# Mixer prologue of the hybrid block: batched K rope and K transpose, the row-scale broadcast moved into the second weave, early sink-block masks, and a shifted attention and split timetable

A Trainium2 kernel in Tile, reviewed for correctness before it was run.

## The reference

~~~python
import jax, jax.numpy as jnp
from jax import lax
import numpy as np
D_MODEL = 1024
BATCH = 1
SEQ = 512
DEPTH = 2
ATT_HEADS = 8
ATT_KV_HEADS = 2
ATT_HEAD_DIM = 64
ATT_GROUP = ATT_HEADS // ATT_KV_HEADS
WINDOW = 128
ATT_BLOCK = 128
ROPE_DIM = ATT_HEAD_DIM // 4
ROPE_THETA = 500000.0
M_HEADS = 4
M_QK_DIM = 64
M_V_DIM = 128
M_CHUNK = 64
D_FF = 4 * D_MODEL
EPS = 1e-6
ATT_Q_W = ATT_HEADS * ATT_HEAD_DIM
ATT_KV_W = ATT_KV_HEADS * ATT_HEAD_DIM
M_QK_W = M_HEADS * M_QK_DIM
M_V_W = M_HEADS * M_V_DIM
IN_WIDTHS = (ATT_Q_W, ATT_KV_W, ATT_KV_W, M_QK_W, M_QK_W, M_V_W, M_V_W, 2 * M_HEADS, 2 * D_MODEL)
D_IN = sum(IN_WIDTHS)
kernel_name = "hybrid_swa_mlstm_gated_block"
def rmsnorm(x, gain):
    x32 = x.astype(jnp.float32)
    inv = lax.rsqrt(jnp.mean(x32 * x32, axis=-1, keepdims=True) + EPS)
    return (x32 * inv).astype(x.dtype) * gain
def rope_tables(seq_len):
    pos = jnp.arange(seq_len, dtype=jnp.float32)
    inv_freq = ROPE_THETA ** (-jnp.arange(0, ROPE_DIM, 2, dtype=jnp.float32) / ROPE_DIM)
    ang = pos[:, None] * inv_freq[None, :]
    return jnp.cos(ang), jnp.sin(ang)
def partial_rope(x, cos, sin):
    half = ROPE_DIM // 2
    x1 = x[..., :half].astype(jnp.float32)
    x2 = x[..., half:ROPE_DIM].astype(jnp.float32)
    c = cos[None, :, None, :]
    s = sin[None, :, None, :]
    return jnp.concatenate([(x1 * c - x2 * s).astype(x.dtype),
                            (x2 * c + x1 * s).astype(x.dtype),
                            x[..., ROPE_DIM:]], axis=-1)
def sliding_window_attention(q, k, v, sinks):
    B, S, _, hd = q.shape
    nb = S // ATT_BLOCK
    qb = q.reshape(B, nb, ATT_BLOCK, ATT_KV_HEADS, ATT_GROUP, hd)
    def with_prev(t):
        tb = t.reshape(B, nb, ATT_BLOCK, ATT_KV_HEADS, hd)
        prev = jnp.pad(tb, ((0, 0), (1, 0), (0, 0), (0, 0), (0, 0)))[:, :-1]
        return jnp.concatenate([prev, tb], axis=2)
    kb, vb = with_prev(k), with_prev(v)
    scores = jnp.einsum('bnqhgd,bnkhd->bnhgqk', qb, kb).astype(jnp.float32) * (hd ** -0.5)
    blk = jnp.arange(nb)[:, None, None]
    qpos = blk * ATT_BLOCK + jnp.arange(ATT_BLOCK)[None, :, None]
    kpos = (blk - 1) * ATT_BLOCK + jnp.arange(2 * ATT_BLOCK)[None, None, :]
    valid = (kpos >= 0) & (kpos <= qpos) & (qpos - kpos < WINDOW)
    scores = jnp.where(valid[None, :, None, None], scores, -jnp.inf)
    sink = sinks.astype(jnp.float32).reshape(ATT_KV_HEADS, ATT_GROUP)[None, None, :, :, None, None]
    m = jnp.maximum(jnp.max(scores, axis=-1, keepdims=True), sink)
    p = jnp.exp(scores - m)
    probs = (p / (jnp.sum(p, axis=-1, keepdims=True) + jnp.exp(sink - m))).astype(v.dtype)
    out = jnp.einsum('bnhgqk,bnkhd->bnqhgd', probs, vb)
    return out.reshape(B, S, ATT_HEADS * hd)
def mlstm_chunkwise(q, k, v, i_pre, f_pre):
    f32 = jnp.float32
    B, S, H, dk = q.shape
    dv = v.shape[-1]
    L = M_CHUNK
    nc = S // L
    def chunks(t):
        return t.astype(f32).reshape(B, nc, L, H, -1).transpose(0, 1, 3, 2, 4)
    q = chunks(q) * (dk ** -0.5)
    k = chunks(k)
    v = chunks(v)
    log_f = jax.nn.log_sigmoid(f_pre.astype(f32)).reshape(B, nc, L, H).transpose(0, 1, 3, 2)
    log_i = i_pre.astype(f32).reshape(B, nc, L, H).transpose(0, 1, 3, 2)
    b = jnp.cumsum(log_f, axis=-1)
    g = b[..., -1]
    w_end = g[..., None] - b + log_i
    m_loc = jnp.max(w_end, axis=-1)
    e = jnp.exp(w_end - m_loc[..., None])
    dC = jnp.einsum('bnhlv,bnhlk->bnhvk', v * e[..., None], k)
    dn = jnp.einsum('bnhl,bnhlk->bnhk', e, k)
    def step(carry, inp):
        C, n, m = carry
        dC_c, dn_c, g_c, m_loc_c = inp
        m_new = jnp.maximum(g_c + m, m_loc_c)
        a = jnp.exp(g_c + m - m_new)
        s = jnp.exp(m_loc_c - m_new)
        C_new = a[..., None, None] * C + s[..., None, None] * dC_c
        n_new = a[..., None] * n + s[..., None] * dn_c
        return (C_new, n_new, m_new), (C, n, m)
    init = (jnp.zeros((B, H, dv, dk), f32), jnp.zeros((B, H, dk), f32), jnp.zeros((B, H), f32))
    xs = (jnp.moveaxis(dC, 1, 0), jnp.moveaxis(dn, 1, 0), jnp.moveaxis(g, 1, 0), jnp.moveaxis(m_loc, 1, 0))
    _, (C_prev, n_prev, m_prev) = lax.scan(step, init, xs)
    C_prev = jnp.moveaxis(C_prev, 0, 1)
    n_prev = jnp.moveaxis(n_prev, 0, 1)
    m_prev = jnp.moveaxis(m_prev, 0, 1)
    causal = jnp.tril(jnp.ones((L, L), dtype=bool))
    log_d = jnp.where(causal, b[..., :, None] - b[..., None, :] + log_i[..., None, :], -jnp.inf)
    log_inter = b + m_prev[..., None]
    m_t = jnp.maximum(log_inter, jnp.max(log_d, axis=-1))
    w = jnp.exp(log_d - m_t[..., None]) * jnp.einsum('bnhlk,bnhsk->bnhls', q, k)
    a_inter = jnp.exp(log_inter - m_t)
    num = jnp.einsum('bnhls,bnhsv->bnhlv', w, v) + a_inter[..., None] * jnp.einsum('bnhvk,bnhlk->bnhlv', C_prev, q)
    den = jnp.sum(w, axis=-1) + a_inter * jnp.einsum('bnhk,bnhlk->bnhl', n_prev, q)
    h = num / jnp.maximum(jnp.abs(den), jnp.exp(-m_t))[..., None]
    return h.transpose(0, 1, 3, 2, 4).reshape(B, S, H, dv)
def hybrid_layer(x, cos, sin, norm_mix, w_in, att_q_norm, att_k_norm, att_sinks, m_gate_bias,
                 m_head_norm, w_att_branch, w_m_branch, w_out, norm_ffn, w_ff1, w_ff2):
    B, S, _ = x.shape
    h = rmsnorm(x, norm_mix)
    z = h @ w_in
    splits = [int(s) for s in np.cumsum(IN_WIDTHS)[:-1]]
    q_a, k_a, v_a, q_m, k_m, v_m, o_m, if_m, gates = jnp.split(z, splits, axis=-1)
    q_a = partial_rope(rmsnorm(q_a.reshape(B, S, ATT_HEADS, ATT_HEAD_DIM), att_q_norm), cos, sin)
    k_a = partial_rope(rmsnorm(k_a.reshape(B, S, ATT_KV_HEADS, ATT_HEAD_DIM), att_k_norm), cos, sin)
    v_a = v_a.reshape(B, S, ATT_KV_HEADS, ATT_HEAD_DIM)
    att = sliding_window_attention(q_a, k_a, v_a, att_sinks)
    i_pre, f_pre = jnp.split(if_m + m_gate_bias, 2, axis=-1)
    hm = mlstm_chunkwise(q_m.reshape(B, S, M_HEADS, M_QK_DIM),
                         k_m.reshape(B, S, M_HEADS, M_QK_DIM),
                         v_m.reshape(B, S, M_HEADS, M_V_DIM), i_pre, f_pre).astype(x.dtype)
    hm = rmsnorm(hm, m_head_norm.reshape(M_HEADS, M_V_DIM)).reshape(B, S, M_V_W)
    hm = hm * jax.nn.sigmoid(o_m)
    g_a, g_m = jnp.split(gates, 2, axis=-1)
    mixed = jax.nn.sigmoid(g_a) * (att @ w_att_branch) + jax.nn.sigmoid(g_m) * (hm @ w_m_branch)
    x = x + mixed @ w_out
    u = jax.nn.relu(rmsnorm(x, norm_ffn) @ w_ff1)
    return x + (u * u) @ w_ff2
def setup_inputs(seed: int = 0) -> dict:
    key = jax.random.key(seed)
    ks = jax.random.split(key, 16)
    nrm = jax.random.normal
    f32 = jnp.float32
    x = nrm(ks[0], (BATCH, SEQ, D_MODEL), f32)
    norm_mix = 1.0 + 0.02 * nrm(ks[1], (DEPTH, D_MODEL), f32)
    w_in = nrm(ks[2], (DEPTH, D_MODEL, D_IN), f32) * D_MODEL ** -0.5
    att_q_norm = 1.0 + 0.02 * nrm(ks[3], (DEPTH, ATT_HEAD_DIM), f32)
    att_k_norm = 1.0 + 0.02 * nrm(ks[4], (DEPTH, ATT_HEAD_DIM), f32)
    att_sinks = 0.5 * nrm(ks[5], (DEPTH, ATT_HEADS), f32)
    i_bias = -1.0 + 0.1 * nrm(ks[6], (DEPTH, M_HEADS), f32)
    f_bias = 3.0 + 0.5 * nrm(ks[7], (DEPTH, M_HEADS), f32)
    m_gate_bias = jnp.concatenate([i_bias, f_bias], axis=-1)
    m_head_norm = 1.0 + 0.02 * nrm(ks[8], (DEPTH, M_V_W), f32)
    w_att_branch = nrm(ks[9], (DEPTH, ATT_Q_W, D_MODEL), f32) * ATT_Q_W ** -0.5
    w_m_branch = nrm(ks[10], (DEPTH, M_V_W, D_MODEL), f32) * M_V_W ** -0.5
    w_out = nrm(ks[11], (DEPTH, D_MODEL, D_MODEL), f32) * D_MODEL ** -0.5
    norm_ffn = 1.0 + 0.02 * nrm(ks[12], (DEPTH, D_MODEL), f32)
    w_ff1 = nrm(ks[13], (DEPTH, D_MODEL, D_FF), f32) * D_MODEL ** -0.5
    w_ff2 = nrm(ks[14], (DEPTH, D_FF, D_MODEL), f32) * D_FF ** -0.5
    return {"x": x, "norm_mix": norm_mix, "w_in": w_in, "att_q_norm": att_q_norm,
            "att_k_norm": att_k_norm, "att_sinks": att_sinks, "m_gate_bias": m_gate_bias,
            "m_head_norm": m_head_norm, "w_att_branch": w_att_branch, "w_m_branch": w_m_branch,
            "w_out": w_out, "norm_ffn": norm_ffn, "w_ff1": w_ff1, "w_ff2": w_ff2}
def reference(x, norm_mix, w_in, att_q_norm, att_k_norm, att_sinks, m_gate_bias, m_head_norm,
              w_att_branch, w_m_branch, w_out, norm_ffn, w_ff1, w_ff2):
    cos, sin = rope_tables(x.shape[1])
    for layer in range(DEPTH):
        x = hybrid_layer(x, cos, sin, norm_mix[layer], w_in[layer], att_q_norm[layer],
                         att_k_norm[layer], att_sinks[layer], m_gate_bias[layer],
                         m_head_norm[layer], w_att_branch[layer], w_m_branch[layer],
                         w_out[layer], norm_ffn[layer], w_ff1[layer], w_ff2[layer])
    return x
_drawn_inputs = setup_inputs
def setup_inputs(seed=0):
    import zlib
    import numpy as np
    out = dict(_drawn_inputs(seed))
    spreads = {}
    factors = {'norm_mix': 3.077,
     'att_q_norm': 8.0,
     'att_k_norm': 8.0,
     'att_sinks': 33.714,
     'm_head_norm': 7.728}
    for name, (base, spread) in spreads.items():
        noise = np.random.default_rng([zlib.crc32(name.encode()), seed]).standard_normal(out[name].shape)
        drawn = base * np.exp(spread * noise) if base else spread * noise
        out[name] = __import__('jax').numpy.asarray(drawn.astype(out[name].dtype))
    for name, factor in factors.items():
        out[name] = (out[name] * factor).astype(out[name].dtype)
    return out
~~~

## The kernel before

This version passed the check below.

Parts that the change does not touch are left out, as marked.

~~~python
from contextlib import ExitStack
import concourse.bass as bass
import concourse.tile as tile
from concourse import mybir
from concourse._compat import with_exitstack
from concourse.masks import make_identity
F32 = mybir.dt.float32
F32R = mybir.dt.float32r
BF16 = mybir.dt.bfloat16
I32 = mybir.dt.int32
AF = mybir.ActivationFunctionType
ALU = mybir.AluOpType
AX = mybir.AxisListType
P = 128
T = 512
NB = T // P
D = 1024
KT = D // P
DFF = 4096
DEPTH = 2
EPS = 1e-6
HQ, HKV, HD = 8, 2, 64
MH, MQK, MV = 4, 64, 128
ROPE = 16
C_Q, C_K, C_V, C_QM, C_VM, C_OM, C_IF, C_G = 0, 512, 640, 768, 1280, 1792, 2304, 2312
NEG = -1.0e30
LATE_FIRST = [4, 5, 6, 7, 0, 1, 2, 3]
SPL = 5
LN_EXP = "natural_log_exp_and_others"
@with_exitstack
def hybrid_kernel(ctx, tc, x, norm_mix, w_in, att_q_norm, att_k_norm, att_sinks, m_gate_bias,
# ... lines 32 to 42 left out
    const = ctx.enter_context(tc.tile_pool(name="const", bufs=1))
    small = ctx.enter_context(tc.tile_pool(name="small", bufs=3))
    inp = ctx.enter_context(tc.tile_pool(name="inp", bufs=1))
    psum = ctx.enter_context(tc.tile_pool(name="psum", bufs=1, space=bass.MemoryType.PSUM))
    paux = ctx.enter_context(tc.tile_pool(name="paux", bufs=2, space=bass.MemoryType.PSUM))
# ... lines 48 to 52 left out
    def pool(phase, name, bufs):
        now[name] = phase.enter_context(tc.tile_pool(name=name, bufs=bufs, reuse_waits="tile"))
        return now[name]
    def slot(dt=F32, shape=(P, T)):
        return now["act"].tile(list(shape), dt, tag="a", name=nm("a"))
    def temp(dt=F32):
        return now["tmp"].tile([P, T], dt, tag="t", name=nm("t"))
    turn_of = [0]
    def banks(which=None):
# ... lines 62 to 64 left out
        return [psum.tile([P, T], F32, tag=f"{which}{n}", name=nm("mm")) for n in range(2)]
    def aux(shape=(P, T)):
        return paux.tile(list(shape), F32, tag="aux", name=nm("aux"))
    def sm(shape, tag, bufs=None):
        return small.tile(list(shape), F32, tag=tag, name=nm(tag), bufs=bufs)
# ... lines 70 to 72 left out
    ident = const.tile([P, P], F32, name="ident")
    make_identity(nc, ident)
    ones = const.tile([P, P], F32, name="ones")
    gp.memset(ones, 1.0)
    tri_u = const.tile([P, P], F32, name="tri_u")
    tri_l = const.tile([P, P], F32, name="tri_l")
# ... lines 79 to 82 left out
    neg = const.tile([MH, P], F32, name="neg")
    gp.memset(neg, NEG)
    grow = const.tile([24, P], F32, name="grow")
    gcol = const.tile([P, 40], F32, name="gcol")
    def gains(row, c0):
        n = row.shape[0]
        gps = aux([P, n])
# ... lines 90 to 97 left out
    cosx = const.tile([P, NB, ROPE], F32, name="cosx")
    sinx = const.tile([P, NB, ROPE], F32, name="sinx")
    nc.gpsimd.dma_start(cosx, rope_cos.rearrange("(b p) r -> p b r", p=P))
    nc.gpsimd.dma_start(sinx, rope_sin.rearrange("(b p) r -> p b r", p=P))
    gq = const.tile([P, DEPTH, ROPE], F32, name="gq")
    gk = const.tile([P, DEPTH, ROPE], F32, name="gk")
    sinks = const.tile([P, DEPTH, HQ], F32, name="sinks")
    gbias = const.tile([P, DEPTH, 2 * MH], F32, name="gbias")
# ... lines 106 to 109 left out
    for n, (g, src, by) in enumerate(((gq, att_q_norm, HD ** -0.5), (gk, att_k_norm, 1.0))):
        ct = const.tile([P, DEPTH, NB, ROPE], F32, name=f"ct{n}")
        st = const.tile([P, DEPTH, NB, ROPE], F32, name=f"st{n}")
# ... lines 113 to 118 left out
        gc = const.tile([P, DEPTH], F32, name=f"gc{n}")
# ... lines 120 to 125 left out
    nsinks = const.tile([P, DEPTH, HQ], F32, name="nsinks")
    ve.tensor_scalar(nsinks, sinks, -1.0, None, op0=ALU.mult)
    chunks = [0]
    def chunk(src, width=T):
        with tc.high_priority():
            raw = now["wraw"].tile([P, T], F32, tag="w", name=nm("w"))
# ... lines 132 to 144 left out
            wh = now["wsp"].tile([P, T], F32R, tag="wh", name=nm("wh"))
            wl = now["wsp"].tile([P, T], F32R, tag="wl", name=nm("wl"))
# ... lines 147 to 156 left out
    last_split = [None, None]
    def split(src, scale=None, get=lambda: slot(F32R)):
        h, lo = get(), get()
        if scale is None:
# ... lines 161 to 165 left out
        return h, lo
    def mm3(ps, sh, sl, mh, ml, first, last, **kw):
        pe.matmul(ps, sh, mh, start=first, stop=False, **kw)
        pe.matmul(ps, sh, ml, start=False, stop=False, **kw)
        pe.matmul(ps, sl, mh, start=False, stop=last, **kw)
    def group_steps(acts, srcs, evac, width, mm, order=None, end_pair=False):
        order = order or list(range(len(acts)))
        n = len(order) - 2 if end_pair else len(order)
# ... lines 174 to 187 left out
    def feat_steps(acts, srcs, evac):
        def mm(ps, c, w, a, first, last):
            mm3(ps, w[0][:, c], w[1][:, c], a[0], a[1], first, last)
        return group_steps(acts, srcs, evac, T, mm)
    def tok_steps(acts, srcs, evac, width=T, order=None, end_pair=False):
        def mm(ps, c, w, a, first, last):
            mm3(ps[:, :width], a[0][:, c], a[1][:, c], w[0][:, :width], w[1][:, :width], first, last)
        return group_steps(acts, srcs, evac, width, mm, order, end_pair)
    def weave(fill, side=()):
        side = sorted(side, key=lambda e: e[0])
        at = 0.0
        for width, f in fill:
            while side and side[0][0] <= at + 1e-6:
                side.pop(0)[1]()
            f()
            at += width
        for _, f in side:
            f()
    def rsqrt(dst, v, tag):
        shape = list(v.shape)
        t = sm(shape, tag + "t", 1)
        sc.activation(t, v, AF.Ln)
        sc.activation(dst, t, AF.Exp, scale=-0.5)
        t2 = sm(shape, tag + "u", 1)
        ve.tensor_tensor(t2, dst, dst, op=ALU.mult)
        ve.tensor_tensor(t2, t2, v, op=ALU.mult)
        ve.tensor_scalar(t2, t2, -0.5, 1.5, op0=ALU.mult, op1=ALU.add)
        ve.tensor_tensor(dst, dst, t2, op=ALU.mult)
    class Norm:
        def __init__(self, gain):
            self.gain, self.acts, self.hi, self.lo, self.big = gain, [None] * KT, {}, {}, None
            self.ss = sm([P, NB, 2], "nss", 2)
        def squares(self, j):
            for b in range(NB):
                with tc.issue_after(last_split[0].ins):
                    sc.activation(junk, xtok[b // 2][j][:, b % 2, :], AF.Square, accum_out=self.ss[:, b, j:j + 1])
        def turn(self, k):
            ps = aux()
            for b in range(NB):
                pe.transpose(ps[:, b * P:(b + 1) * P], xtok[b // 2][k // 4][:, b % 2, (k % 4) * P:(k % 4 + 1) * P], ident)
            if self.big is None:
                self.big = [inp.tile([P, KT, T], F32R, tag=f"i{n}", name=nm("i")) for n in range(2)]
            to = [t[:, k, :] for t in self.big]
            self.acts[k] = split(ps, self.gain(k), get=lambda: to.pop(0))
            self.hi[k], self.lo[k] = last_split
        def steps(self, j, at, by):
            return ([(at + by * k, lambda k=k: self.turn(4 * j + k)) for k in range(4)]
                    + [(at + 4 * by, lambda: self.squares(j))])
        def inverse(self):
            v = sm([P, NB], "nv")
            ve.tensor_tensor(v, self.ss[:, :, 0], self.ss[:, :, 1], op=ALU.add)
            ve.tensor_scalar(v, v, 1.0 / D, EPS, op0=ALU.mult, op1=ALU.add)
            self.inv = sm([P, 2, NB], "ninv", 2)
            ve.reciprocal(self.inv[:, 0, :], v)
            ve.tensor_scalar(self.inv[:, 1, :], self.inv[:, 0, :], -1.0, None, op0=ALU.mult)
        def columns(self):
            v = sm([P, NB], "nv")
            ve.tensor_tensor(v, self.ss[:, :, 0], self.ss[:, :, 1], op=ALU.add)
            ve.tensor_scalar(v, v, 1.0 / D, EPS, op0=ALU.mult, op1=ALU.add)
            self.col = sm([P, NB], "ncol")
            rsqrt(self.col, v, "nr")
            return self.col
        def along(self):
            with tc.high_priority():
                dg = temp()
                for b in range(NB):
                    ve.tensor_scalar(dg[:, b * P:(b + 1) * P], ident, self.col[:, b:b + 1], None, op0=ALU.mult)
                pb = aux()
                pe.matmul(pb, ones, dg, start=True, stop=True)
                row = temp()
                sc.activation(row, pb, AF.Copy)
            return row
    junk = const.tile([P, T], BF16, name="junk")
    xtok = [[const.tile([P, 2, T], F32, name=f"x{t}_{j}") for j in range(2)] for t in range(2)]
    norm = norm0 = Norm(lambda k: g_mix(0, k))
    first_loads = []
    def load_x(k, n, t, by):
        c = k % 4 * P
        first_loads.append(by.dma_start(
            xtok[t][k // 4][:, :, c:c + n * P],
            x[0, 2 * t * P:2 * (t + 1) * P, k * P:(k + n) * P].rearrange("(i p) n -> p i n", p=P)))
    with tc.high_priority():
        load_x(0, 1, 0, nc.sync)
        nc.scalar.dma_start(grow[0:16, :], norm_mix.rearrange("l (k p) -> (l k) p", p=P))
        load_x(0, 1, 1, nc.scalar)
        load_x(1, 1, 0, nc.sync)
        load_x(1, 1, 1, nc.scalar)
        for k in range(2, KT, 2):
            for t in range(2):
                load_x(k, 2, t, nc.sync if (k, t) != (2, 1) else nc.scalar)
        warm = aux()
        for n in range(8):
            pe.matmul(warm[:, 0:P], ones, ones, start=True, stop=True)
        gains(grow[0:16, :], 0)
        norm.turn(0)
        norm.turn(1)
    nc.gpsimd.dma_start(grow[0:16, :], norm_ffn.rearrange("l (k p) -> (l k) p", p=P))
    nc.gpsimd.dma_start(grow[16:24, :], m_head_norm.rearrange("l (k p) -> (l k) p", p=P))
    half = ctx.enter_context(tc.tile_pool(name="half", bufs=1, reuse_waits="tile"))
    def halves_of(dt=F32):
        return [half.tile([P, 4, T], dt, tag=f"u{g}", name=nm("u")) for g in range(2)]
    dram = ctx.enter_context(tc.tile_pool(name="dram", bufs=1, space=bass.MemoryType.DRAM))
    SUMS = {"A": ((0, 0), (0, 1)), "D": ((0, 1), (1, 1)), "B": ((0, 0), "D"), "C": ((1, 0), "B")}
    mark = const.tile([1, 2], F32, name="mark")
    jobs, sums = [], {}
    def w2_rows(l, part, i, j, h):
        r0 = DFF // 2 * h + T * part + 2 * P * i
        return w_ff2[l, r0:r0 + 2 * P, j * T:(j + 1) * T]
    class Sums:
        def __init__(self, l, part, rows, names="ADBC"):
            self.rows = lambda i, j, h: rows(l, part, i, j, h)
            self.t = {n: dram.tile([T, T], F32, tag=nm("sum"), name=nm("sum")) for n in names}
        def to(self, n, h):
            return self.t[n][2 * P * h:2 * P * (h + 1), :]
        def of(self, b, h):
            return self.to(b, h) if b in SUMS else self.rows(*b, h)
        def copy(self, n, h):
            with tc.issue_after(last_wh[0].ins):
                nc.scalar.dma_start(self.to(n, h), self.of(SUMS[n][0], h))
        def add(self, n, h):
            m = gp.tensor_copy(mark, f32(last_wh[1][0:1, 0:2]))
            with tc.issue_after(m.ins):
                nc.gpsimd.dma_start(self.to(n, h), self.of(SUMS[n][1], h), accum_op=ALU.add, max_dma_last_dim=4 * T)
        def copies(self, names):
# ... lines 312 to 314 left out
    def plan_sums(l):
# ... lines 316 to 318 left out
        for q in p:
            names = ("D", "DABC")[q is p[3]]
            jobs.extend(q.copies(names) + q.adds(names.replace("C", "")) + [lambda: None] * 2 * (q is p[3])
                        + q.adds(names[3:]))
    def beat():
        if jobs:
            jobs.pop(0)()
    def beats(*at):
        return [(a, beat) for a in at]
    def mixer(l, norm, late, order, phase):
        W = w_in[l]
# ... lines 330 to 336 left out
        sel = mid.tile([P, MH, P], F32R, tag="sel", name=nm("sel"))
        gp.memset(f32(sel), 0.0)
        for r in (0, 32):
            gp.affine_select(out=sel[r:r + MH], in_=ones[r:r + MH, 0:1].unsqueeze(2).to_broadcast([MH, MH, P]),
                             compare_op=ALU.is_equal, fill=0.0, base=0,
                             pattern=[[-1, MH], [0, P]], channel_multiplier=1)
        cm2 = mid.tile([P, T], F32R, tag="cm2", name=nm("cm"))
        gp.memset(f32(cm2), 0.0)
        acts = norm.acts
        q_tok = [slot() for _ in range(NB)]
        kvi = mid.tile([P, NB, 264], F32, tag="kvi", name=nm("kvi"))
        row = []
        def ev_q(b, ps):
            sc.activation(q_tok[b], ps, AF.Copy, scale=norm.col[:, b:b + 1])
        def ev_kv(b, ps):
            sc.activation(kvi[:, b, :], ps, AF.Copy, scale=norm.col[:, b:b + 1])
        weave(tok_steps(acts, wcols(C_Q, 512), ev_q, order=order)
              + tok_steps(acts, lambda k: [W[k * P:(k + 1) * P, C_K:C_K + 256],
                                           W[k * P:(k + 1) * P, C_IF:C_IF + 8]], ev_kv, width=264),
              late + [(6.9, norm.columns), (10.0, lambda: row.append(norm.along()))])
        ig = sm([P, NB, MH], "ig", 1)
        fg = sm([P, NB, MH], "fg", 1)
        fa = sm([P, NB, MH], "fa", 1)
        fw = sm([P, NB, MH], "fw", 1)
        fr = sm([P, NB, MH], "fr", 1)
        fl = sm([P, NB, MH], "fl", 1)
        lf = sm([P, NB, MH], "lf", 1)
        bl = sm([P, 2, NB, MH], "bl", 1)
        gr = sm([MH, NB], "gr", 1)
        acol = sm([P, NB, MH], "acol", 1)
        bias = sm([P, NB, NB, MH], "bias", 1)
        cms = []
        mp = sm([MH, NB], "mp", 1)
        em = sm([P, NB, MH], "em", 1)
        def gating0():
            ve.tensor_tensor(ig, kvi[:, :, 256:260],
                             gbias[:, l:l + 1, 0:MH].to_broadcast([P, NB, MH]), op=ALU.add)
            ve.tensor_tensor(fg, kvi[:, :, 260:264],
                             gbias[:, l:l + 1, MH:].to_broadcast([P, NB, MH]), op=ALU.add)
            ve.scalar_tensor_tensor(fa, fg, -1.0, fg, op0=ALU.mult, op1=ALU.min)
            sc.activation(fa, fa, AF.Exp)
            ve.tensor_scalar(fw, fa, 1.0, None, op0=ALU.add)
            ve.tensor_scalar(fr, fw, -1.0, None, op0=ALU.add)
            ve.tensor_tensor(fr, fa, fr, op=ALU.subtract)
            sc.activation(fl, fw, AF.Ln)
            ve.tensor_tensor(fl, fl, fr, op=ALU.add)
            ve.scalar_tensor_tensor(lf, fg, 0.0, fl, op0=ALU.min, op1=ALU.subtract)
        def gating1():
            bps = aux([P, 3 * NB * MH])
            pe.matmul(bps[:, 0:16], tri_u, lf.rearrange("p b h -> p (b h)"), start=True, stop=True)
            pe.matmul(bps[:, 16:32], ones, lf.rearrange("p b h -> p (b h)"), start=True, stop=True)
            for b in range(NB):
                pe.matmul(bps[:MH, 32 + b:33 + b], lf[:, b, :], ones[:, 0:1], start=True, stop=True)
            ve.tensor_copy(bl.rearrange("p a b h -> p (a b h)"), bps[:, 0:32])
            ve.tensor_copy(gr, bps[:MH, 32:36])
# ... lines 392 to 396 left out
        def gating2():
            cm = temp()[:MH, :]
            cms.append(cm)
            aps = aux([MH, T])
            for b in range(NB):
                pe.transpose(aps[:, b * P:(b + 1) * P], acol[:, b, :], ident)
            ve.memset(mp, 0.0)
            for b in range(NB):
                s_ = slice(b * P, (b + 1) * P)
                ve.tensor_tensor_scan(cm[:, s_], aps[:, s_], neg, mp[:, b:b + 1],
                                      op0=ALU.max, op1=ALU.max)
# ... lines 408 to 410 left out
        def gating3():
            cm = cms[0]
            sc.activation(cm2[0:MH, :], cm, AF.Copy)
            ve.tensor_tensor(cm2[32:32 + MH, :], cm, f32(cm2[0:MH, :]), op=ALU.subtract)
            cps = aux([P, NB * MH])
            for b in range(NB):
                pe.transpose(cps[:, b * MH:(b + 1) * MH], cm[:, b * P:(b + 1) * P], ident[:MH, :MH])
            ve.tensor_tensor(em.rearrange("p b h -> p (b h)"), cps,
                             bl[:, 0].rearrange("p b h -> p (b h)"), op=ALU.add)
            sc.activation(em, em, AF.Exp, scale=-1.0)
        ssq = sm([P, NB, 10], "ssq", 1)
        for b in range(NB):
            sq = temp()
            gp.tensor_tensor(sq, q_tok[b], q_tok[b], op=ALU.mult)
            ve.tensor_reduce(ssq[:, b, 0:8], sq.rearrange("p (h d) -> p h d", d=HD), axis=AX.X, op=ALU.add)
        sqk = temp()
        gp.tensor_tensor(sqk.rearrange("p (b c) -> p b c", b=NB), kvi[:, :, 0:128], kvi[:, :, 0:128],
                         op=ALU.mult)
        ve.tensor_reduce(ssq[:, :, 8:10], sqk.rearrange("p (b h d) -> p b h d", b=NB, d=HD),
                         axis=AX.X, op=ALU.add)
        ve.tensor_scalar(ssq, ssq, 1.0 / HD, EPS, op0=ALU.mult, op1=ALU.add)
        rqk = sm([P, NB, 10], "rqk", 1)
        rsqrt(rqk, ssq, "rq")
        kT = mid.tile([P, 2, HKV, (NB + 1) * P], F32R, tag="mid10", name=nm("kT"))
        kTh, kTl = kT[:, 0], kT[:, 1]
        v2 = mid.tile([P, NB, HKV, 2, HD], F32R, tag="mid4", name=nm("v2"))
        v4 = kvi[:, :, 128:256].rearrange("p b (h d) -> p b h d", d=HD)
        sc.activation(v2[:, :, :, 0, :], v4, AF.Copy)
        ve.tensor_tensor(v2[:, :, :, 1, :], v4, f32(v2[:, :, :, 0, :]), op=ALU.subtract)
        def rope(xv, b, nh):
            r0 = 0 if nh == HQ else 8
            ct, st = tabs[nh != HQ]
            ve.tensor_tensor(xv, xv, rqk[:, b, r0:r0 + nh].unsqueeze(2).to_broadcast([P, nh, HD]), op=ALU.mult)
            t1 = sm([P, nh, ROPE], f"rp{nh}", 1)
            t2 = sm([P, nh, ROPE], f"rq{nh}", 1)
            gp.tensor_tensor(t1, xv[:, :, 0:ROPE], ct[:, l, b:b + 1, :].to_broadcast([P, nh, ROPE]), op=ALU.mult)
            gp.tensor_tensor(t2[:, :, 0:8], xv[:, :, 8:16],
                             st[:, l, b:b + 1, 0:8].to_broadcast([P, nh, 8]), op=ALU.mult)
            gp.tensor_tensor(t2[:, :, 8:16], xv[:, :, 0:8],
                             st[:, l, b:b + 1, 8:16].to_broadcast([P, nh, 8]), op=ALU.mult)
            gp.tensor_tensor(xv[:, :, 0:ROPE], t1, t2, op=ALU.add)
        att_hl = halves_of(F32R)
        att_acts = [tuple(t[:, j, :] for t in att_hl) for j in range(4)]
        qT, sps, parts = {}, {}, {}
        tri_i = tri_l.bitcast(I32)
        def k_vec(b):
            rope(kvi[:, b, 0:128].rearrange("p (h d) -> p h d", d=HD), b, HKV)
        def k_tr(b):
            ps = aux([P, P])
            pe.transpose(ps, kvi[:, b, 0:128], ident)
            for h in range(HKV):
                r = slice(64 * h, 64 * h + 64)
                o = slice(64 - 64 * h, 128 - 64 * h)
                c = slice((b + 1) * P, (b + 2) * P)
                g = gcols[1][r, l:l + 1]
                sc.activation(kTh[r, h, c], ps[r, :], AF.Copy, scale=g)
                sc.activation(kTh[o, h, c], ps[r, :], AF.Copy, scale=g)
                ve.scalar_tensor_tensor(kTl[r, h, c], ps[r, :], g, f32(kTh[r, h, c]), op0=ALU.mult, op1=ALU.subtract)
                ve.tensor_copy(kTl[o, h, c], f32(kTl[r, h, c]))
        def q_vec(b):
            rope(q_tok[b].rearrange("p (h d) -> p h d", d=HD), b, HQ)
        def q_tr(b):
            ps = aux()
            for j in range(4):
                pe.transpose(ps[:, j * P:(j + 1) * P], q_tok[b][:, j * P:(j + 1) * P], ident)
            for j in range(2):
                qT[b, j] = temp(F32R)
                t4 = qT[b, j].rearrange("p (n i t) -> p n i t", n=2, i=2)
                p4 = ps[:, 2 * j * P:2 * (j + 1) * P].rearrange("p (n t) -> p n t", n=2)
                for i in range(2):
                    r = slice(64 * i, 64 * i + 64)
                    o = slice(64 - 64 * i, 128 - 64 * i)
                    g = gcols[0][r, l:l + 1]
                    sc.activation(t4[r, :, i, :], p4[r], AF.Copy, scale=g)
                    ve.scalar_tensor_tensor(t4[o, :, i, :], p4[r], g, f32(t4[r, :, i, :]), op0=ALU.mult,
                                            op1=ALU.subtract)
        def att_scores(b, kv, hp):
            if hp == 0:
                sps[b, kv] = temp()
            ps = aux()
            for i in range(2):
                c = 2 * hp + i
                lhs = qT[b, kv][:, c * P:(c + 1) * P]
                o = ps[:, i * 2 * P:(i + 1) * 2 * P]
                ks = slice(b * P, (b + 2) * P)
                if b == 0:
                    o, ks = o[:, P:], slice(P, 2 * P)
                pe.matmul(o, lhs, kTh[:, kv, ks], start=True, stop=False)
                pe.matmul(o, lhs, kTl[:, kv, ks], start=False, stop=True)
            p4 = ps.rearrange("p (h w k) -> p h w k", h=2, w=2)
            dst = sps[b, kv][:, hp * 2 * P:(hp + 1) * 2 * P].rearrange("p (h k) -> p h k", h=2)
            if b == 0:
                gp.memset(dst, NEG)
            else:
                sc.activation(dst, p4[:, :, 0, :], AF.Copy)
            ve.copy_predicated(dst, tri_i.unsqueeze(1).to_broadcast([P, 2, P]), p4[:, :, 1, :])
        def att_softmax(b, kv):
            sp = sps[b, kv]
            s3 = sp.rearrange("p (h k) -> p h k", h=4)
            hs = slice(4 * kv, 4 * kv + 4)
            m = sm([P, 4], "m")
            ve.tensor_reduce(m, s3, axis=AX.X, op=ALU.max)
            ve.scalar_tensor_tensor(m, m, -1.0, nsinks[:, l, hs], op0=ALU.mult, op1=ALU.min)
            es = sm([P, 4], "es")
            ve.tensor_tensor(es, sinks[:, l, hs], m, op=ALU.add)
            den = sm([P, 4], "den")
            for i in range(4):
                sc.activation(s3[:, i, :], s3[:, i, :], AF.Exp, bias=m[:, i:i + 1],
                              accum_out=den[:, i:i + 1])
            sc.activation(es, es, AF.Exp)
            ve.tensor_tensor(den, den, es, op=ALU.add)
            ve.reciprocal(den, den)
            ve.tensor_tensor(s3, s3, den.unsqueeze(2).to_broadcast([P, 4, P]), op=ALU.mult)
        def att_probs(b, kv):
            sp = sps[b, kv]
            pt = aux()
            for i in range(4):
                pe.transpose(pt[:, i * P:(i + 1) * P], sp[:, i * P:(i + 1) * P], ident)
            hl = split(pt, get=lambda: temp(F32R))
            parts[b, kv] = [(hl, b)]
            if b > 0:
                prev = [temp(F32R) for _ in hl]
                for src, dst in zip(hl, prev):
                    s3, d3 = (t.rearrange("p (h q) -> p h q", h=4) for t in (src, dst))
                    gp.affine_select(out=d3, in_=s3, compare_op=ALU.is_gt, fill=0.0, base=0,
                                     pattern=[[0, 4], [-1, P]], channel_multiplier=1)
                    gp.affine_select(out=s3, in_=s3, compare_op=ALU.is_ge, fill=0.0, base=0,
                                     pattern=[[0, 4], [1, P]], channel_multiplier=-1)
                parts[b, kv].append((prev, b - 1))
        def att_out(b, kv):
            po = aux()
            ls = parts[b, kv]
            for n, (pr, kb) in enumerate(ls):
                vb = v2[:, kb, kv].rearrange("p i d -> p (i d)")
                for m, p_ in enumerate(pr):
                    pe.matmul(po, vb, p_, start=n + m == 0, stop=n == len(ls) - 1 and m == 1)
            low, both = temp(), temp()
            sc.activation(low[0:64, :], po[64:128, :], AF.Copy)
            p4, l4 = (t[0:64, :].rearrange("p (j i t) -> p j i t", j=2, i=2) for t in (po, low))
            b3 = both[:, 0:2 * P].rearrange("p (j t) -> p j t", j=2)
            for i in range(2):
                ve.tensor_tensor(b3[64 * i:64 * i + 64], p4[:, :, i, :], l4[:, :, i, :], op=ALU.add)
            for j in range(2):
                dh, dl = (a[:, b * P:(b + 1) * P] for a in att_acts[2 * kv + j])
                sc.activation(dh, b3[:, j, :], AF.Copy)
                ve.tensor_tensor(dl, b3[:, j, :], f32(dh), op=ALU.subtract)
        m_q, m_ql, m_k = [None] * MH, [None] * MH, [None] * MH
        qk_raw = {}
        def ev_qk(m, ps):
            t = qk_raw[m] = slot()
            if m < 2:
                ve.scalar_tensor_tensor(t, ps, MQK ** -0.5, row[0], op0=ALU.mult, op1=ALU.mult)
            else:
                ve.tensor_tensor(t, ps, row[0], op=ALU.mult)
        def qk_split(m, i):
            t = qk_raw[m]
            r, o = slice(64 * i, 64 * i + 64), slice(64 - 64 * i, 128 - 64 * i)
            d = slot(F32R)
            sc.activation(d[r], t[r], AF.Copy)
            if m < 2:
                gp.tensor_copy(d[o], f32(d[r]))
                low = slot(F32R)
                gp.memset(f32(low[o]), 0.0)
                ve.tensor_tensor(low[r], t[r], f32(d[r]), op=ALU.subtract)
                m_q[2 * m + i], m_ql[2 * m + i] = d, low
            else:
                ve.tensor_tensor(d[o], t[r], f32(d[r]), op=ALU.subtract)
                m_k[2 * (m - 2) + i] = d
# ... lines 579 to 582 left out
        def back(i):
            with tc.issue_after(i.ins):
                sc.preload_act_table_set(LN_EXP)
        def gate_steps(g, then=lambda: None):
            sg = []
            def ev(m, ps):
                sg.append(slot())
                ve.tensor_tensor(sg[m], ps, row[0], op=ALU.mult)
                if m == 3:
                    then()
            return sg, feat_steps(acts, wcols(C_G + 512 * g, 512), ev)
        vm = []
        def ev_v(b, ps):
            if b == 0:
                vm.append(mid.tile([P, NB, MH, MV + 1], F32, tag="mid10", name=nm("vm")))
                gp.memset(vm[0][:, :, :, MV:], 1.0)
            sc.activation(vm[0][:, b, :, 0:MV], ps.rearrange("p (h v) -> p h v", h=MH), AF.Copy,
                          scale=norm.col[:, b:b + 1])
        units = [(b, kv) for b in range(NB) for kv in range(HKV)]
        side = [(0, lambda: k_vec(0)), (0, lambda: q_vec(0)), (0, lambda: k_vec(1)), (0, lambda: q_vec(1)),
                (7 - 1.25, lambda: k_tr(0)), (7 - 1.75, lambda: q_tr(0))]
        for i, (b, kv) in enumerate(units):
            at = 7 + 1.65 * i
            side += [(at, lambda b=b, kv=kv: att_scores(b, kv, 0)),
                     (at + 1.25, lambda b=b, kv=kv: att_scores(b, kv, 1)),
                     (at + 1.25, lambda b=b, kv=kv: att_softmax(b, kv)),
                     (at + 3.45, lambda b=b, kv=kv: att_probs(b, kv)),
                     (at + 3.45 + 2.2, lambda b=b, kv=kv: att_out(b, kv))]
            if kv == 0 and b + 1 < NB:
                if b + 2 < NB:
                    side += [(at + 1, lambda b=b: k_vec(b + 2)), (at + 1, lambda b=b: q_vec(b + 2))]
                side += [(at + 2 * 1.65 - 1.25, lambda b=b: k_tr(b + 1)), (at + 2 * 1.65 - 1.75, lambda b=b: q_tr(b + 1))]
        side += [(8.45 + 3.0 * i, f) for i, f in enumerate((gating0, gating1, gating2, gating3))]
        side += [(9.6 + 1.65 * n, lambda n=n: qk_split(n // 2, n % 2)) for n in range(8)]
        g0, s0 = gate_steps(0)
        g1, s1 = gate_steps(1, lambda: back(sigmoid(g0 + g1)))
        hm = q_tok
        hss = sm([P, NB, MH], "hss", 1)
        cmbs, wts = {}, {}
        def m_decay(h):
            pb = aux()
            pe.matmul(pb, sel[:, h, :], cm2, start=True, stop=True)
            cmbs[h] = temp()
            sc.activation(cmbs[h], pb, AF.Copy)
        def m_weights(h, s):
            cmb = cmbs[h]
            n = (NB - s) * P
            e = wts[h, s] = temp()
            ve.tensor_scalar(e[:, 0:P], cmb[:, s * P:(s + 1) * P], bias[:, s, s, h:h + 1], None, op0=ALU.max)
            sc.activation(e[:, 0:P], e[:, 0:P], AF.Exp, scale=-1.0, bias=bias[:, s, s, h:h + 1])
            for t in range(s + 1, NB):
                eb = e[:, (t - s) * P:(t - s + 1) * P]
                sc.activation(eb, cmb[:, t * P:(t + 1) * P], AF.Exp, scale=-1.0,
                              bias=bias[:, s, t, h:h + 1])
            gp.affine_select(out=e[:, 0:P], in_=e[:, 0:P], compare_op=ALU.is_ge, fill=0.0,
                             base=0, pattern=[[1, P]], channel_multiplier=-1)
            ps = aux()
            ks = slice(s * P, (s + 1) * P)
            pe.matmul(ps[:, :n], m_k[h][:, ks], m_q[h][:, s * P:], start=True, stop=False)
            pe.matmul(ps[:, :n], m_k[h][:, ks], m_ql[h][:, s * P:], start=False, stop=True)
            ve.tensor_tensor(e[:, :n], e[:, :n], ps[:, :n], op=ALU.mult)
        def m_out(h, t):
            ps = aux([P, MV + 1])
            for s in range(t + 1):
                pe.matmul(ps, wts[h, s][:, (t - s) * P:(t - s + 1) * P], vm[0][:, s, h, :],
                          start=s == 0, stop=s == t)
            dn = sm([P, 1], "dn")
# ... lines 650 to 652 left out
            hs = hm[t][:, h * MV:(h + 1) * MV]
            sc.activation(hs, ps[:, :MV], AF.Copy, scale=dn)
            sc.activation(ps[:, :MV], hs, AF.Square, accum_out=hss[:, t, h:h + 1])
        def m_norm():
# ... lines 657 to 659 left out
            for t in range(NB):
                h3 = hm[t].rearrange("p (h v) -> p h v", h=MH)
                ve.tensor_tensor(h3, h3, hr[:, t, :].unsqueeze(2).to_broadcast([P, MH, MV]), op=ALU.mult)
        prod = []
        def a_steps(g, sg):
            def ev_a(m, ps):
                t = sg[m]
                prod.append(t)
                ve.tensor_tensor(t, t, ps, op=ALU.mult)
            return feat_steps(att_acts, lambda k: [w_att_branch[l, k * P:(k + 1) * P, 512 * g:512 * g + 512]],
                              ev_a)
        def ev_o(b, ps):
            so = temp()
            sc.activation(so, ps, AF.Sigmoid, scale=norm.col[:, b:b + 1])
            ve.tensor_tensor(hm[b], hm[b], so, op=ALU.mult)
            if b == NB - 1:
                sigmoid(g2)
        for h in range(MH):
            at = 28 + 4.65 * h
            side.append((at, lambda h=h: m_decay(h)))
            for i in range(NB):
                side += [(at + 1.75 + 4.65 * i / NB, lambda h=h, i=i: m_weights(h, i)),
                         (at + 4.65 + -0.55 + 4.65 * (i + 0.5) / NB, lambda h=h, i=i: m_out(h, i))]
        side.append((28 + 4.65 * (MH + 1) + -0.55, m_norm))
# ... lines 684 to 714 left out
    def mlp(l, norm, late, phase):
# ... lines 716 to 723 left out
        H = 2 * P
# ... lines 725 to 729 left out
        def w_split(r, behind=None, lo_behind=None):
            with tc.high_priority():
                hi, lo = (spl.tile(list(r.shape), F32R, tag=t, name=nm(t)) for t in ("wh", "wl"))
# ... lines 733 to 741 left out
        def u_split(t):
            with tc.high_priority():
                return pieces(t, *(uspl.tile([P, 4, H], F32R, tag=n, name=nm(n)) for n in ("uh", "ul")))
# ... lines 745 to 753 left out
        def new_u(part):
            if part % 2:
                return halves_of()
            return [uraw.tile([P, 4, T], F32, tag=f"u{g}", name=nm("u")) for g in range(2)]
        class Slot:
            def __init__(self, preps, runs, done=lambda: None, before=lambda: None):
                self.preps, self.runs, self.done, self.before = preps, runs, done, before
        def w1_load(tag, k, n, c0):
            with tc.high_priority():
                r = raws.tile([P, 4, H], F32, tag=tag, bufs=2 if tag == "p" else 1, name=nm("raw"))
# ... lines 764 to 784 left out
        def second(part, u):
            a11, a12, a21, a22 = (u[i][:, :, H * t:H * (t + 1)] for t in range(2) for i in range(2))
            s = uraw.tile([P, 4, H], F32, tag="s", name=nm("s"))
# ... lines 788 to 790 left out
            def load(to, tag, h, src):
                with tc.high_priority():
                    to[h] = raw2.tile([P, 2, T], F32, tag=f"{tag}{h}", name=nm("raw"))
# ... lines 794 to 861 left out
        def left_blocks(temps):
# ... lines 863 to 871 left out
            def keep(which, r):
                with tc.high_priority():
                    lefts[which] = pieces(r, *(hs.tile([P, 4, H], F32R, tag=f"{n}{which}", name=nm("hs")) for n in "hl"))
            def late():
                with tc.high_priority():
                    lefts[7] = pieces(r21, *block(1, 0))
# ... lines 878 to 891 left out
            return late
        def first(part, i, u):
            c0 = T * part + H * i
            ps = {}
# ... lines 896 to 1030 left out
_INS = ['x', 'norm_mix', 'w_in', 'att_q_norm', 'att_k_norm', 'att_sinks', 'm_gate_bias', 'm_head_norm',
        'w_att_branch', 'w_m_branch', 'w_out', 'norm_ffn', 'w_ff1', 'w_ff2']
_OUTS = [((1, T, D), 'float32')]
# ... lines 1034 to 1041 left out
def kernel(**inputs):
# ... lines 1043 to 1051 left out
    for name, a in given.items():
        arrays[f"in_{name}_dram"] = a
        args.append(nc.dram_tensor(f"in_{name}_dram", a.shape, _mybir.dt.from_np(a.dtype), kind="ExternalInput").ap())
    for i, (shape, dtype) in enumerate(_OUTS):
        dt = _mybir.dt.from_np(_np.dtype(dtype))
        args.append(nc.dram_tensor(f"out_{i}_dram", shape, dt, kind="ExternalOutput").ap())
# ... lines 1058 to 1062 left out
~~~

## The change

The change shortens the start of attention in each mixer. K rope and the K transpose now handle all four token blocks in one set of instructions, queued on GpSimd behind the first Q rope so that Q of block 0 is ready first. The row of inverse norms is no longer built at high priority in the first weave but at 1.5 in the second one, before its first consumer. The NEG fill for block 0 scores is issued ahead of time, so attention can start at 5.75 instead of 7, and the `qk_split` steps are re-spaced to make room.

~~~diff
--- before.py
+++ after.py
@@ -247,16 +247,15 @@
             self.col = sm([P, NB], "ncol")
             rsqrt(self.col, v, "nr")
             return self.col
         def along(self):
-            with tc.high_priority():
-                dg = temp()
-                for b in range(NB):
-                    ve.tensor_scalar(dg[:, b * P:(b + 1) * P], ident, self.col[:, b:b + 1], None, op0=ALU.mult)
-                pb = aux()
-                pe.matmul(pb, ones, dg, start=True, stop=True)
-                row = temp()
-                sc.activation(row, pb, AF.Copy)
+            dg = temp()
+            for b in range(NB):
+                ve.tensor_scalar(dg[:, b * P:(b + 1) * P], ident, self.col[:, b:b + 1], None, op0=ALU.mult)
+            pb = aux()
+            pe.matmul(pb, ones, dg, start=True, stop=True)
+            row = temp()
+            sc.activation(row, pb, AF.Copy)
             return row
     junk = const.tile([P, T], BF16, name="junk")
     xtok = [[const.tile([P, 2, T], F32, name=f"x{t}_{j}") for j in range(2)] for t in range(2)]
     norm = norm0 = Norm(lambda k: g_mix(0, k))
@@ -352,9 +351,9 @@
             sc.activation(kvi[:, b, :], ps, AF.Copy, scale=norm.col[:, b:b + 1])
         weave(tok_steps(acts, wcols(C_Q, 512), ev_q, order=order)
               + tok_steps(acts, lambda k: [W[k * P:(k + 1) * P, C_K:C_K + 256],
                                            W[k * P:(k + 1) * P, C_IF:C_IF + 8]], ev_kv, width=264),
-              late + [(6.9, norm.columns), (10.0, lambda: row.append(norm.along()))])
+              late + [(6.9, norm.columns)])
         ig = sm([P, NB, MH], "ig", 1)
         fg = sm([P, NB, MH], "fg", 1)
         fa = sm([P, NB, MH], "fa", 1)
         fw = sm([P, NB, MH], "fw", 1)
@@ -436,33 +435,44 @@
         v2 = mid.tile([P, NB, HKV, 2, HD], F32R, tag="mid4", name=nm("v2"))
         v4 = kvi[:, :, 128:256].rearrange("p b (h d) -> p b h d", d=HD)
         sc.activation(v2[:, :, :, 0, :], v4, AF.Copy)
         ve.tensor_tensor(v2[:, :, :, 1, :], v4, f32(v2[:, :, :, 0, :]), op=ALU.subtract)
+        turned = []
         def rope(xv, b, nh):
-            r0 = 0 if nh == HQ else 8
-            ct, st = tabs[nh != HQ]
-            ve.tensor_tensor(xv, xv, rqk[:, b, r0:r0 + nh].unsqueeze(2).to_broadcast([P, nh, HD]), op=ALU.mult)
+            ct, st = tabs[0]
+            ve.tensor_tensor(xv, xv, rqk[:, b, 0:nh].unsqueeze(2).to_broadcast([P, nh, HD]), op=ALU.mult)
             t1 = sm([P, nh, ROPE], f"rp{nh}", 1)
             t2 = sm([P, nh, ROPE], f"rq{nh}", 1)
             gp.tensor_tensor(t1, xv[:, :, 0:ROPE], ct[:, l, b:b + 1, :].to_broadcast([P, nh, ROPE]), op=ALU.mult)
             gp.tensor_tensor(t2[:, :, 0:8], xv[:, :, 8:16],
                              st[:, l, b:b + 1, 0:8].to_broadcast([P, nh, 8]), op=ALU.mult)
             gp.tensor_tensor(t2[:, :, 8:16], xv[:, :, 0:8],
                              st[:, l, b:b + 1, 8:16].to_broadcast([P, nh, 8]), op=ALU.mult)
-            gp.tensor_tensor(xv[:, :, 0:ROPE], t1, t2, op=ALU.add)
+            turned.append(gp.tensor_tensor(xv[:, :, 0:ROPE], t1, t2, op=ALU.add))
         att_hl = halves_of(F32R)
         att_acts = [tuple(t[:, j, :] for t in att_hl) for j in range(4)]
         qT, sps, parts = {}, {}, {}
         tri_i = tri_l.bitcast(I32)
-        def k_vec(b):
-            rope(kvi[:, b, 0:128].rearrange("p (h d) -> p h d", d=HD), b, HKV)
-        def k_tr(b):
-            ps = aux([P, P])
-            pe.transpose(ps, kvi[:, b, 0:128], ident)
+        def k_vec():
+            k4 = kvi[:, :, 0:128].rearrange("p b (h d) -> p b h d", d=HD)
+            ct, st = (t[:, l].unsqueeze(2) for t in tabs[1])
+            ve.tensor_tensor(k4, k4, rqk[:, :, 8:10].unsqueeze(3).to_broadcast([P, NB, HKV, HD]), op=ALU.mult)
+            t1, t2 = (sm([P, NB, HKV, ROPE], tag, 1) for tag in ("rp2", "rq2"))
+            with tc.issue_after(turned[0].ins):
+                gp.tensor_tensor(t1, k4[:, :, :, 0:ROPE], ct.to_broadcast([P, NB, HKV, ROPE]), op=ALU.mult)
+                gp.tensor_tensor(t2[:, :, :, 0:8], k4[:, :, :, 8:16],
+                                 st[:, :, :, 0:8].to_broadcast([P, NB, HKV, 8]), op=ALU.mult)
+                gp.tensor_tensor(t2[:, :, :, 8:16], k4[:, :, :, 0:8],
+                                 st[:, :, :, 8:16].to_broadcast([P, NB, HKV, 8]), op=ALU.mult)
+                gp.tensor_tensor(k4[:, :, :, 0:ROPE], t1, t2, op=ALU.add)
+        def k_tr():
+            ps = aux()
+            for b in range(NB):
+                pe.transpose(ps[:, b * P:(b + 1) * P], kvi[:, b, 0:128], ident)
             for h in range(HKV):
                 r = slice(64 * h, 64 * h + 64)
                 o = slice(64 - 64 * h, 128 - 64 * h)
-                c = slice((b + 1) * P, (b + 2) * P)
+                c = slice(P, (NB + 1) * P)
                 g = gcols[1][r, l:l + 1]
                 sc.activation(kTh[r, h, c], ps[r, :], AF.Copy, scale=g)
                 sc.activation(kTh[o, h, c], ps[r, :], AF.Copy, scale=g)
                 ve.scalar_tensor_tensor(kTl[r, h, c], ps[r, :], g, f32(kTh[r, h, c]), op0=ALU.mult, op1=ALU.subtract)
@@ -484,9 +494,9 @@
                     sc.activation(t4[r, :, i, :], p4[r], AF.Copy, scale=g)
                     ve.scalar_tensor_tensor(t4[o, :, i, :], p4[r], g, f32(t4[r, :, i, :]), op0=ALU.mult,
                                             op1=ALU.subtract)
         def att_scores(b, kv, hp):
-            if hp == 0:
+            if hp == 0 and b:
                 sps[b, kv] = temp()
             ps = aux()
             for i in range(2):
                 c = 2 * hp + i
@@ -498,13 +508,14 @@
                 pe.matmul(o, lhs, kTh[:, kv, ks], start=True, stop=False)
                 pe.matmul(o, lhs, kTl[:, kv, ks], start=False, stop=True)
             p4 = ps.rearrange("p (h w k) -> p h w k", h=2, w=2)
             dst = sps[b, kv][:, hp * 2 * P:(hp + 1) * 2 * P].rearrange("p (h k) -> p h k", h=2)
-            if b == 0:
-                gp.memset(dst, NEG)
-            else:
+            if b:
                 sc.activation(dst, p4[:, :, 0, :], AF.Copy)
             ve.copy_predicated(dst, tri_i.unsqueeze(1).to_broadcast([P, 2, P]), p4[:, :, 1, :])
+        for kv in range(HKV):
+            sps[0, kv] = temp()
+            gp.memset(sps[0, kv], NEG)
         def att_softmax(b, kv):
             sp = sps[b, kv]
             s3 = sp.rearrange("p (h k) -> p h k", h=4)
             hs = slice(4 * kv, 4 * kv + 4)
@@ -598,23 +609,25 @@
                 gp.memset(vm[0][:, :, :, MV:], 1.0)
             sc.activation(vm[0][:, b, :, 0:MV], ps.rearrange("p (h v) -> p h v", h=MH), AF.Copy,
                           scale=norm.col[:, b:b + 1])
         units = [(b, kv) for b in range(NB) for kv in range(HKV)]
-        side = [(0, lambda: k_vec(0)), (0, lambda: q_vec(0)), (0, lambda: k_vec(1)), (0, lambda: q_vec(1)),
-                (7 - 1.25, lambda: k_tr(0)), (7 - 1.75, lambda: q_tr(0))]
+        first, apart = 5.75, 1.65
+        side = [(0, lambda: q_vec(0)), (0, k_vec), (0, lambda: q_vec(1)),
+                (first - 1.25, k_tr), (first - 1.75, lambda: q_tr(0))]
         for i, (b, kv) in enumerate(units):
-            at = 7 + 1.65 * i
+            at = first + apart * i
             side += [(at, lambda b=b, kv=kv: att_scores(b, kv, 0)),
                      (at + 1.25, lambda b=b, kv=kv: att_scores(b, kv, 1)),
                      (at + 1.25, lambda b=b, kv=kv: att_softmax(b, kv)),
                      (at + 3.45, lambda b=b, kv=kv: att_probs(b, kv)),
                      (at + 3.45 + 2.2, lambda b=b, kv=kv: att_out(b, kv))]
             if kv == 0 and b + 1 < NB:
                 if b + 2 < NB:
-                    side += [(at + 1, lambda b=b: k_vec(b + 2)), (at + 1, lambda b=b: q_vec(b + 2))]
-                side += [(at + 2 * 1.65 - 1.25, lambda b=b: k_tr(b + 1)), (at + 2 * 1.65 - 1.75, lambda b=b: q_tr(b + 1))]
+                    side.append((at + 1, lambda b=b: q_vec(b + 2)))
+                side.append((at + 2 * apart - 1.75, lambda b=b: q_tr(b + 1)))
+        side.append((1.5, lambda: row.append(norm.along())))
         side += [(8.45 + 3.0 * i, f) for i, f in enumerate((gating0, gating1, gating2, gating3))]
-        side += [(9.6 + 1.65 * n, lambda n=n: qk_split(n // 2, n % 2)) for n in range(8)]
+        side += [(12.5 + 1.4 * n, lambda n=n: qk_split(n // 2, n % 2)) for n in range(8)]
         g0, s0 = gate_steps(0)
         g1, s1 = gate_steps(1, lambda: back(sigmoid(g0 + g1)))
         hm = q_tok
         hss = sm([P, NB, MH], "hss", 1)
~~~

## The check

The check is the build for the chip, then a run in the instruction-level simulator with its race detector on. The run must end, and the outputs must be finite and agree with the reference within bounds. The ways it can end:

A. it passes
B. a data race: two accesses to the same memory (SBUF, PSUM or DRAM) that nothing orders, a PSUM bank conflict among them
C. a semaphore race: a wait that different increments can meet, or an increment or clear that is not ordered with a wait and can change what the wait sees
D. deadlock or hang: instructions wait on each other for ever, whether the build finds the cycle, the simulator stops, or the run times out
E. NaN or inf turns up in an output or on the way
F. wrong values: finite, but they differ from the reference by more than the check allows
G. a read of memory that was never written or still holds another tile's data, or an access out of bounds
H. the build refuses the kernel: no space, an operand or instruction that the hardware rules do not allow, or a check of the builder such as low-precision accumulation
I. the chip stops the program with an error

## The review, before the run

**`row` before use.** `ev_qk` and the gate `ev` read `row[0]` while the code is traced. The append now sits at 1.5 in `side`, and `weave` pops entries at or below `at` before each fill step. The old timetable put `qk_split(0, 0)` at 9.6, so `ev_qk` falls near the end of an eight-step group, well after 1.5. `norm.col` exists by then, from `norm.columns` at 6.9 in the first weave. The lambda reads `norm` late, but `ev_v` and `ev_o` already did. Safe.

**`turned[0]`.** `weave` sorts stably, and `q_vec(0)` precedes `k_vec` at key 0, so the list is filled. The `issue_after` edge points back to a Q add that needs nothing from the K rope, so it closes no cycle. `q_vec(1)` reuses `rp8`/`rq8` after `q_vec(0)`'s add and does not depend on K.

**Shapes of K rope.** `k4` is [P, 4, 2, 64] with free steps 264, 64, 1. `rqk[:, :, 8:10].unsqueeze(3)` has steps 10, 1, 0. `ct` is [P, 4, 1, 16], broadcast over heads. All have three free dims. The existing `v4` subtraction already passes a 264/64/1 operand to the Vector engine. The skill page on DVE scalar operands describes the two-tensor layout as three 3-D patterns, so these fit. Both products read columns 0:16 before the final add overwrites them, and Tile orders this by overlap. The values equal the per-block version: same `tabs[1]`, same columns 8:10.

**K transpose.** Four [128,128] fp32 transposes fill one `aux()` bank of 512 columns, as `Norm.turn` does; nothing accumulates there. The destination `slice(P, (NB + 1) * P)` is 512 wide and matches `ps[r, :]`. Block 0 of `kT` stays unwritten, but `att_scores` with `b == 0` uses `slice(P, 2 * P)`, and `b >= 1` starts at column 128. No uninitialised read. `k_tr` at 4.5 precedes the first scores at 5.75, and its bank is finished with inside the function, so two `aux` slots remain enough.

**Block 0 masks.** `gp.memset(sps[0, kv], NEG)` covers all 512 columns. `copy_predicated` then reads only `p4[:, :, 1, :]`, the halves the matmuls write. The result is unchanged, and Tile orders the GpSimd write against the Vector write.

**Temp slots (tag `t`).** With row, qT, sps, split probabilities and `low`/`both`, the new peak is at `att_out(1, 0)`, 14.7:
- `row` and `cm`: 2
- `qT[2,1]`, `qT[3,0]`, `qT[3,1]`: 3
- `sps[2,0]`, `sps[2,1]`: 2
- the parts of (1,0) and (1,1): 8
- `low`, `both`: 2

That is 17. The old timetable reaches the same 17 at 15.95, also between `gating2` (14.45) and `gating3` (17.45). The two early `sps` tiles only raise the count where it is low: four live while `dg` exists.

**Slots of tag `a`.** Later `qk_split` holds `qk_raw` longer. Assuming the hidden fill runs qk, g0, g1 in groups of eight, the count after g0 is about 17 instead of 18. After g1 it is 24 both ways: 4 `q_tok`, 12 splits, 8 gates. The last split at 22.3 still precedes `m_weights` at 29.75.

**Order inside attention.** `q_tr(b+1)` stays 1.75 ahead of its scores and `q_vec(b+2)` well ahead of its transpose. Softmax follows the second score half through stable sorting at an equal key.

**Priority.** Dropping `high_priority` from `along` affects scheduling only; the data dependencies remain.

**Names.** `first` and `apart` are locals of `mixer`; `def first` is in `mlp`, and the `first` in the `mm` helpers is a parameter.

**Least trust: SBUF space.** `rp2` and `rq2` grow from 128 to 512 bytes per partition, 768 bytes more in a pool that lives throughout. The visible tiles and slot peaks suggest a phase not far from the roughly 208 KiB that the SBUF page gives as usable. The buffer counts are hidden, so this cannot be closed by a line. A slot deadlock is the next risk, but every tag's live count stays at its old peak.

Chances: A 0.86, B 0.01, C 0.01, D 0.04, E 0.01, F 0.02, G 0.01, H 0.04, I 0.00.

Forecast: A.

## The result

The version passed the check. It also gave the right result on a Trainium2 chip.

## Which parts matter

Each of these was run through the same check:

- the change without its part at lines 251 to 258 (from `with tc.high_priority():`) of the kernel before: passed the check
- the change without its part at lines 488 to 507 (from `if hp == 0:`) of the kernel before: passed the check

## Why

The version passed, and it also ran correctly on a chip. The two runs with a part left out passed as well. So neither the removal of `tc.high_priority()` from `along` nor the early block 0 masks is needed for correctness, and neither does harm. The rest below is read from the code.

**`row`.** The append moved from 10.0 in the first weave to `side.append((1.5, lambda: row.append(norm.along())))`. Both `ev_qk` and the gate `ev` index `row[0]` while the code is traced. `weave` pops due side entries before each fill step, so the list is filled before the first evacuation of the qk group. An append placed after that evacuation would have ended the build with an index error. On the device, the dependency through the tile orders the `AF.Copy` that writes `row` before its readers. Priority plays no part in that, and the run that kept the high priority agrees.

**K rope.** `k4` covers the same columns 0:128 of each block. The scale is `rqk[:, :, 8:10]`, the two K columns, and the tables come from `tabs[1]`. Both products read columns 0:16 before the last add overwrites them, and overlap tracking keeps that order. `with tc.issue_after(turned[0].ins):` needs a filled list. `q_vec(0)` precedes `k_vec` at key 0, and Python's sort keeps that order. With the two swapped, `turned[0]` would have failed while tracing. The edge points back to a Q add that needs nothing from the K rope (it shares only `rqk`, computed before both), so it closes no cycle.

**K transpose.** Four 128-column transposes fill one 512-column `aux()` tile, as in `Norm.turn`. The destination `c = slice(P, (NB + 1) * P)` is also 512 columns wide. Left at one block, the source `ps[r, :]` and the destination would have disagreed in shape. Columns 0:128 of `kT` stay unwritten, as before. Block 0 reads `slice(P, 2 * P)`, and later blocks start at column `b * P`, which is at least 128.

**Block 0 scores.** `gp.memset(sps[0, kv], NEG)` writes all 512 columns. Then `ve.copy_predicated` replaces only the unmasked places, from the half that the matmuls wrote. The condition `if hp == 0 and b:` carries the change. Without `and b`, block 0 would get a fresh tile at `hp == 0`, and its masked places would never be written before the softmax reads them.

**Slots.** The early `sps` tiles now come before `dg`, `row` and `qT` in the first-write order of tag `t`. Their memset has no input to wait for, only a slot. The two tiles then hold their slots until `att_probs` of block 0 has read them, and the build and the run showed that enough slots were left. Later `qk_split` times move reads of `qk_raw` further behind their writers, and hold its slots of tag `a` longer. The last one, at 22.3, is ahead of `m_weights` at 29.75.

**Space.** `rp2` and `rq2` grow by 384 bytes per partition each, 768 together. The build accepted this.

**Not settled.** The pool sizes and the fill order of the second weave are in lines left out, so the spare slots and bytes are unknown. The batched K path, the moved `row` and the new times were not reverted one by one (not run).

## On a chip

A simulator pass does not show the timing of a chip, nor orderings that only silicon can break; here the stated result adds that the output was right on a Trainium2 chip. For the batched K rope the GPSIMD Engine Reference in the Trainium skill gives a reason: each Pool core works on its own 16 partitions, and these elementwise steps never read a partition that another core wrote. Whether the new timetable is faster is shown by nothing above.

## The review in hindsight

The forecast was right. Three steps decided it. `row` is appended before the first reader is traced, `turned[0]` is filled because the sort is stable, and unwritten K columns are never read, since block 0 uses `slice(P, 2 * P)` and later blocks start at column 128 or beyond. Each was tied to a line.

The review called the block 0 masks equivalent and the priority a matter of scheduling only. The two runs with a part left out agree with both.

One argument was thinner than its wording. "every tag's live count stays at its old peak" rests on visible uses and an assumed fill order, while the buffer counts are hidden. The review also argued the early `sps` tiles by count alone. Slots of a tag go in first-write order, so it also had to be seen that the new first writers, two memsets, wait for no data. The review did not say it. It rules out a wait for data; that the slots suffice is shown by the build and the run.

The place named as least trusted, SBUF space, was fairly left open: the growth of 768 bytes was counted correctly, and only the build could confirm that it fits.

## What to carry to other kernels

When a fill is hoisted out of a step, check that the step no longer allocates a fresh tile for the same name, that the early fill waits for nothing that comes later in its tag's order, and that the slots suffice while the early tile holds one until its last reader. When per-block work is batched, recount the source and destination widths, the column ranges the readers start from, and the bytes of every enlarged scratch tile. When a value built during tracing moves to another timetable, find its first reader in trace order; dropping a priority hint, as the passes with and without it show here, need not touch correctness.
